# A change to a kernel

A Trainium2 kernel in raw Bass. Each change is traced through the code before it is run; then its result is given, and at the end why.

## The inputs

From the reference program:

~~~python
D_MODEL = 1024
BATCH = 1
SEQ = 1024
DEPTH = 1
PLE_DIM = 256
EPS = 1e-6
GLA_HEADS = 4
GLA_DK = 64
GLA_DV = 128
GLA_RANK = 16
GLA_TAU = 16.0
GLA_CHUNK = 64
GLA_WIDTH = GLA_HEADS * GLA_DV
NSA_HEADS = 8
NSA_KV_HEADS = 2
NSA_GROUP = NSA_HEADS // NSA_KV_HEADS
NSA_DH = 64
NSA_WIDTH = NSA_HEADS * NSA_DH
NSA_KVW = NSA_KV_HEADS * NSA_DH
CMP_LEN = 32
CMP_STRIDE = 16
CMP_HIDDEN = 2 * NSA_DH
SLC_BLOCK = 64
SLC_TOPN = 16
WINDOW = 512
Q_BLOCK = 128
N_BRANCH = 3
ROPE_THETA = 500000.0
ROPE_DIM = NSA_DH // 4
MIX_WIDTH = GLA_WIDTH + NSA_WIDTH
SPLIT_SIZES = [
    GLA_HEADS * GLA_DK,
    GLA_HEADS * GLA_DK,
    GLA_WIDTH,
    GLA_RANK,
    GLA_WIDTH,
    NSA_WIDTH,
    NSA_KVW, NSA_KVW,
    NSA_KVW, NSA_KVW,
    NSA_KVW, NSA_KVW,
    NSA_HEADS * N_BRANCH,
    NSA_WIDTH,
]
IN_WIDTH = int(sum(SPLIT_SIZES))
SPLIT_POINTS = [int(v) for v in np.cumsum(SPLIT_SIZES)[:-1]]
kernel_name = "hymba_gla_nsa_sandwich_ple"
_drawn_inputs = setup_inputs
def setup_inputs(seed: int = 0) -> dict:
    key = jax.random.key(seed)
    ks = jax.random.split(key, 24)
    f32 = jnp.float32
    def nrm(k, shape, scale):
        return jax.random.normal(k, shape, f32) * scale
    def gain(k, shape):
        return 1.0 + 0.01 * jax.random.normal(k, shape, f32)
    L = DEPTH
    return {
        "x": nrm(ks[0], (BATCH, SEQ, D_MODEL), 1.0),
        "p": nrm(ks[1], (DEPTH, BATCH, SEQ, PLE_DIM), 1.0),
        "pre_norm": gain(ks[2], (L, D_MODEL)),
        "w_in": nrm(ks[3], (L, D_MODEL, IN_WIDTH), D_MODEL ** -0.5),
        "gla_a_up": nrm(ks[4], (L, GLA_RANK, GLA_HEADS * GLA_DK), GLA_RANK ** -0.5),
        "gla_a_bias": nrm(ks[5], (L, GLA_HEADS * GLA_DK), 0.1),
        "gla_out_norm": gain(ks[6], (L, GLA_DV)),
        "cmp_pos_k": nrm(ks[7], (L, CMP_LEN, NSA_DH), 0.02),
        "cmp_w1_k": nrm(ks[8], (L, CMP_LEN * NSA_DH, CMP_HIDDEN), (CMP_LEN * NSA_DH) ** -0.5),
        "cmp_w2_k": nrm(ks[9], (L, CMP_HIDDEN, NSA_DH), CMP_HIDDEN ** -0.5),
        "cmp_pos_v": nrm(ks[10], (L, CMP_LEN, NSA_DH), 0.02),
        "cmp_w1_v": nrm(ks[11], (L, CMP_LEN * NSA_DH, CMP_HIDDEN), (CMP_LEN * NSA_DH) ** -0.5),
        "cmp_w2_v": nrm(ks[12], (L, CMP_HIDDEN, NSA_DH), CMP_HIDDEN ** -0.5),
        "w_out": nrm(ks[13], (L, MIX_WIDTH, D_MODEL), MIX_WIDTH ** -0.5),
        "post_norm": gain(ks[14], (L, D_MODEL)),
        "ple_proj": nrm(ks[15], (L, PLE_DIM, D_MODEL), PLE_DIM ** -0.5),
        "ple_gate": nrm(ks[16], (L, D_MODEL, D_MODEL), D_MODEL ** -0.5),
        "ple_norm": gain(ks[17], (L, D_MODEL)),
    }
def setup_inputs(seed=0):
    import zlib
    import numpy as np
    out = dict(_drawn_inputs(seed))
    spreads = {}
    factors = {'pre_norm': 4.432,
     'gla_out_norm': 46.924,
     'cmp_pos_k': 90.107,
     'cmp_pos_v': 157.159,
     'post_norm': 124.55,
     'ple_norm': 200.0,
     'gla_a_bias': 2.776}
    for name, (base, spread) in spreads.items():
        noise = np.random.default_rng([zlib.crc32(name.encode()), seed]).standard_normal(out[name].shape)
        drawn = base * np.exp(spread * noise) if base else spread * noise
        out[name] = __import__('jax').numpy.asarray(drawn.astype(out[name].dtype))
    for name, factor in factors.items():
        out[name] = (out[name] * factor).astype(out[name].dtype)
    return out
~~~

## The kernel

This version passes the check below. Parts that the changes do not touch are left out, as marked.

~~~python
from contextlib import ExitStack
import numpy as np
import concourse.bass as bass
from concourse import mybir
F32 = mybir.dt.float32
F32R = mybir.dt.float32r
BF16 = mybir.dt.bfloat16
U16 = mybir.dt.uint16
U32 = mybir.dt.uint32
ALU = mybir.AluOpType
ACT = mybir.ActivationFunctionType
FREE = mybir.AxisListType.X
P = 128
SEQ, DM = 1024, 1024
NT = SEQ // P
# ... lines 16 to 18 left out
NH, NKV, DH = 8, 2, 64
# ... lines 20 to 28 left out
GQ, GV_, GA, GZ_ = 0, 512, 1024, 1040
# ... lines 30 to 79 left out
def build_program(nc, a):
# ... lines 81 to 108 left out
    GV = sb("gla_v", [P, NT, 512], F32, R3 + 16384)
    KSW = sb("rot_keys", [P, NT, 4, DH], F32, R4)
    AG = sb("gate_rank_T", [P, SEQ], F32, R4 + 8192)
# ... lines 112 to 124 left out
    VS = sb("v_hi_lo", [P, NT, 2, NKV, P], F32R, R5)
# ... lines 126 to 191 left out
    MK = sb("masks", [P, M_END], U16, R6)
# ... lines 193 to 215 left out
    def sem(name):
        return ctx.enter_context(nc.semaphore(name))
# ... lines 218 to 232 left out
    s_pws = sem("pos_products_summed")
    s_cb = sem("pos_bias_summed")
    s_cbr = sem("pos_bias_read")
    s_zm = sem("nsa_gate_made")
    s_gprod = sem("gla_out_gated")
    s_xtr = sem("x_turned")
    s_xhi = sem("xT_hi_made")
    s_xlo = sem("xT_lo_made")
    s_raw = [sem(f"w_raw_in{i}") for i in range(RAW)]
    s_whi = sem("w_hi_made")
    s_wlo = sem("w_lo_made")
    s_wused = sem("w_used")
    s_bank = sem("bank_done")
    s_eva = sem("bank_read_act")
    s_evd = sem("bank_read_dve")
    s_sig = sem("sigmoid_made")
    s_vhi = sem("v_hi_made")
    s_gain = sem("gla_z_gained")
    s_d = sem("dve_chain")
    s_a = sem("act_chain")
    s_cmp = sem("cmp_hidden")
    s_csig = sem("cmp_sigmoid")
    s_ch = sem("cmp_silu")
    s_cout = sem("cmp_out")
    s_cvh = sem("cmp_v_hi")
    s_cend = sem("cmp_end")
    s_mean = sem("pool_mean")
    s_gtr = sem("gates_turned")
    s_gt = sem("gates_read")
    s_dg = sem("diagonal_read")
    s_zero = sem("states_zeroed")
    s_oge = sem("gla_out_copied")
    s_gm = sem("gla_masks_in")
    s_mk = sem("masks_in")
    s_h = sem("x_again_in")
    s_pin = sem("p_in")
    s_gn = sem("gains_in")
    s_soft = sem("softplus_steps")
    s_dec_t = sem("decay_exp_tile")
    s_ddk = sem("decay_diff_k")
    s_la = sem("gla_rank_up")
    s_z = sem("gla_z_made")
    s_sp = sem("gla_softplus")
    s_b = sem("gla_b_made")
    s_dec_d = sem("decay_diff")
    s_dec_e = sem("decay_exp")
    s_dec_x = sem("decay_mul")
    s_dec_q = sem("decay_mul_q")
    s_prod = sem("qk_products")
    s_diag = sem("diagonal")
    s_lv = sem("level_scores")
    s_cp = sem("level_taken")
    s_kdec = sem("k_dec_made")
    s_qdec = sem("q_dec_made")
    s_kt = sem("k_turned")
    s_ktn = sem("k_tok")
    s_ds = sem("state_add")
    s_st = sem("state_new")
    s_o = sem("gla_out")
    s_og = sem("gla_out_read")
    s_orms = sem("gla_rms")
    s_gend = sem("gla_end")
    s_qtr = sem("qk_turned")
    s_qhi = sem("qk_hi")
    s_qlo = sem("qk_lo")
    s_kcopy = [[sem(f"keys_copied_{pair}_{half}") for half in range(2)] for pair in range(2)]
    s_qk = sem("scores")
    s_ttr = sem("scores_masked")
    s_exp = sem("probs")
    s_rg = sem("gate_over_sum")
    s_rcp = sem("sum_inverted")
    s_vcz = sem("vc_zeroed")
    s_cqk = sem("cmp_scores")
    s_csum = sem("cmp_scores_summed")
    s_cmask = sem("cmp_scores_masked")
    s_cmax = sem("cmp_max_made")
    s_csub = sem("cmp_max_taken")
    s_cexp = sem("cmp_probs")
    s_cadd = sem("cmp_probs_summed")
    s_norm = sem("probs_scaled")
    s_normd = sem("probs_scaled_dve")
    s_norma = sem("probs_scaled_act")
    s_pt = sem("probs_turned")
    s_phi = sem("pT_hi_made")
    s_plo = sem("pT_lo_made")
    s_pv = sem("pv_done")
    s_ob = sem("o_half_copied")
    s_oev = sem("o_read")
    s_nend = sem("nsa_tile_end")
    s_mtr = sem("mix_turned")
    s_mhi = sem("mixT_hi")
    s_mlo = sem("mixT_lo")
    s_nhi = sem("nsaT_hi")
    s_nlo = sem("nsaT_lo")
    s_hss = sem("mix_sumsq")
    s_hr = sem("mix_rms")
    s_hh = sem("h_made")
    s_htr = sem("h_turned")
    s_hhi = sem("hT_hi_made")
    s_hlo = sem("hT_lo_made")
    s_ptr = sem("p_turned")
    s_pphi = sem("p_hi_made")
    s_pplo = sem("p_lo_made")
    s_ess = sem("e_sumsq")
    s_er = sem("e_rms")
    s_eo = sem("out_made")
    s_te = sem("last_e_made")
    s_tss = sem("last_sumsq")
    s_tr = sem("last_rms")
    s_to = sem("last_normed")
    s_ty = sem("last_gained")
    s_tf = sem("last_tile_made")
    s_oh = sem("h_stored")
    s_acc = sem("out_added")
    s_out = sem("out_stored")
    plain = {"gv", "nq", "woA", "woB"}
    wide = {"woA", "woB", "pgA", "pgB", "ppA", "ppB"}
    def reader(c, b):
        name = chunks[c][0]
        if name in plain:
            return "A" if b % 2 == 0 else "D"
        return "A" if name in ("pgA", "pgB") else "D"
    order = [(c, b) for c in range(len(chunks)) for b in range(chunks[c][3])]
    read_count = {}
    n_read = {"A": 0, "D": 0}
    for c, b in order:
        e = reader(c, b)
        n_read[e] += 1
        read_count[c, b] = n_read[e]
    def wait_read(eng, c, b):
        eng.wait_ge(s_eva if reader(c, b) == "A" else s_evd, read_count[c, b])
    def wait_chunk_read(eng, c):
        last = {reader(c, b): b for b in range(chunks[c][3])}
        for b in last.values():
            wait_read(eng, c, b)
    piece = [(c, k) for c in range(len(chunks)) for k in range(chunks[c][2])]
    def final_piece(c):
        return chunks[c][2] - (2 if chunks[c][0] in wide else 1)
    def place(c, b):
        col, t = divmod(b, 4)
        return t + 4 * (chunks[c][0][2] == "B"), slice(512 * col, 512 * col + 512)
    used_count = []
    for c, k in piece:
        used_count.append((used_count[-1] if used_count else 0) + (c > 0 and k < final_piece(c)))
    def wait_used(eng, i):
        c, k = piece[i]
        if k < final_piece(c):
            eng.wait_ge(s_wused, used_count[i])
        elif k == chunks[c][2] - 1:
            eng.wait_ge(s_bank, bank0[c + 1])
        else:
            eng.wait_ge(s_bank, bank0[c] + 4)
    def normed(t):
        return TMP[:, t]
    def w_hi(i):
        if i < KD:
            return AGW[:, i, RHI:]
        late = i - (len(piece) - 2)
        return Wh[:, i % SPLIT] if late < 0 else WX[:, late, 0]
    def w_lo(i):
        late = i - (len(piece) - 2)
        return Wl[:, i % SPLIT] if late < 0 else WX[:, late, 1]
    def w_in(i):
        return AGR[:, i] if i < KD else raw[:, i % RAW]
    def wait_loaded(eng, i):
        if i < KD:
            eng.wait_ge(s_ag[[lo <= i < hi for lo, hi in LOADS].index(True)], 48)
        else:
            eng.wait_ge(s_raw[i % RAW], 16 * ((i - KD) // RAW + 1))
    def turned_parts(u):
        lo, hi = GROUPS[min(u // 4, 2)]
        ks = [2 * (u % 4), 2 * (u % 4) + 1] if u < KD else [u - KD]
        return [(k, lo, hi, bank(3 + u % 5)[:, n * 256:n * 256 + (hi - lo) * P]) for n, k in enumerate(ks)]
    def halves(ap, z, first):
        v = ap.rearrange("p c (n z) -> p (c n) z", z=z)
        return v[:, :, 0:z // 2] if first else v[:, :, z // 2:z]
    def level_bank(lev, half, par):
        return 4 * (lev % 3 == 1 or lev == 6) + 2 * half + par
    qorder = ((3, 2, 1, 0, 4, 5, 6, 7), (7, 0, 6, 1, 5, 2, 4, 3))
    EARLY = 4
    TRING, ORING = 2, 2
    steps = [(kv, qt, br) for kv in range(NKV) for qt in qorder[kv] for br in range(3)]
    def head_column(g):
        return (g % 2 * 2 + g // 2) * P
    def span(qt, br):
        if br == 0:
            return 0, NCMP
        n = qt + 1 if br == 1 else min(qt + 1, WT)
        return (qt + 1 - n) * P, n * P
    units = []
    first_unit = []
    for s, (kv, qt, br) in enumerate(steps):
# ... lines 425 to 431 stand in the diff
            event_of[s_, g_] = len(events)
            events.append((s_, g_))
    def masked_count(s, g):
        return sum(1 for t, h in events[:event_of[s, g] + 1] if steps[t][2])
    def turned_width(s):
        return GRP * P if steps[s][2] else 2 * P
    def compressed_count(s):
        return s // 3 + 1
    def bank_pair(s, g):
        return event_of[s, g] % 2 * 2
    def pair_freed(s, g):
        return events[event_of[s, g] - 2] if event_of[s, g] >= 2 else None
    def scores_at(s, g):
        nk = span(*steps[s][1:])[1]
        first = 128 if nk == 640 else 0
        b = bank_pair(s, g)
        return PSUM[:, b:b + 2].rearrange("p a b -> p (a b)")[:, first:first + nk], 512 - first
    def scaled_count(e, s):
        return sum(scaler[br].count(e) for _, _, br in steps[:s + 1])
    stacks = [("k", 0, 0), ("k", 1, 0)] + [("q", h, 0) for h in range(4)] + [("c", 0, 0)] \
        + [("q", 0, 1), ("k", 0, 1), ("q", 1, 1), ("k", 1, 1), ("q", 2, 1), ("q", 3, 1)]
    soon = 10
    stack_bank = [4, 5, 0, 2, 4, 5, 4] + [5, 4, 5] + [1, 3, 1]
# ... lines 455 to 461 stand in the diff
        late = EARLY <= s // 3 < EARLY + 2 and s % 3 == 1
        return first_unit[s - 5 + late]
    def stacks_needed(step):
        kv, qt, br = step
        if qt >= NT // 2:
            return len(stacks)
        need = [("q", 2 * kv + 1, 0), ("c", 0, 0) if br == 0 else ("k", br - 1, 0)]
        return max(stacks.index(x) for x in need) + 1
    def keys_needed(step):
        kv, qt, br = step
        return [(br - 1, half) for half in range(1 + (qt >= NT // 2))] if br else []
    def attention_timeline():
        ops, after = {}, {}
# ... lines 475 to 491 stand in the diff
            ops["gate_z", b] = "V", 690, 0
            after["gate_z", b] = [("gate_end", b)]
            ops["first_mul", b] = "V", 680, 100
            after["first_mul", b] = []
            ops["gate_mul", b] = "V", 680, 0
            after["gate_mul", b] = [("gate_sig", 0), ("gate_z", 3)]
        ops["gate_sig", 0] = "A", 5320, 0
        after["gate_sig", 0] = [("gate_z", 2), ("first_mul", 3)]
        for u, (kind, _, half) in enumerate(stacks):
            before = [v for v in range(u) if stack_bank[v] == stack_bank[u]]
            late = 16 if u >= soon else 0
            ops["stack_turn", u] = "P", {"q": 600, "k": 600, "c": 450}[kind], late
            after["stack_turn", u] = [("stack_lo", v) for v in before[-1:]]
            if u in stack_piece:
                after["stack_turn", u] += [("gate_mm", stack_piece[u])]
            elif half:
                after["stack_turn", u] += [("gate_end", 3), ("gate_z", gate_bank["nzB"].index(stack_bank[u]))]
            ops["stack_hi", u] = "A", {"q": 1200, "k": 600, "c": 280}[kind], late
            after["stack_hi", u] = [("stack_turn", u)]
            ops["stack_lo", u] = "V", {"q": 1390, "k": 690, "c": 290}[kind], late
            after["stack_lo", u] = [("stack_hi", u)]
# ... lines 513 to 522 stand in the diff
            after_pair = lambda f: [] if f is None else [("mask_max", GRP * f[0] + f[1]) if steps[f[0]][2] else ("csum", f[0])]
            reuse = ("turn", buffer_free(s) - 1)
# ... lines 525 to 531 stand in the diff
                    ops[kind, s] = eng, dur, s
                    after[kind, s] = deps + [("gate_mul", 3)] * (s == 3 * EARLY)
# ... lines 534 to 544 stand in the diff
                ops["scale" + e, n] = e if e != "P" else "G", {"V": 0.7, "A": 0.84, "P": 2.5}[e] * nk + {"V": 210, "A": 285, "P": 285}[e], s
                after["scale" + e, n] = [("gates", s)]
            ops["gate", s] = "V", 173, s
            after["gate", s] = [("exponent", GRP * s + GRP - 1)]
            ops["gates", s] = "G", 200, s
            after["gates", s] = [("gate", s)]
        for u, (s, i) in enumerate(units):
            j = s // 3
            few = steps[s][2] == 0
            ops["turn", u] = "P", 380 if few else 600, s
            after["turn", u] = ([("scale" + scaler[steps[s][2]][g], GRP * s + g) for g in range(GRP)]
                                if steps[s][2] else [("cscale", s)]) + [("low", u - TRING), ("stack_lo", soon - 1)]
            ops["high", u] = "A", 384 if few else 597, s
# ... lines 558 to 564 stand in the diff
            after["half", j] = [("values", first_unit[3 * j + 3] - 1), ("output", j - 1)]
            last = j == 2 * NT - 1
            ops["output", j] = "V", 1300 if last else 870, 3 * j + 2
            after["output", j] = [("half", j), ("gate_mul", 3), ("gated", j - 1)]
            if not last:
                ops["gated", j] = "G", 680, 3 * j + 2
                after["gated", j] = [("output", j)]
        ops["gla_rms", 0] = "G", 3400, 2
        after["gla_rms", 0] = []
        for t in range(4, NT):
            ops["gla_gate", t] = "G", 1350, 40
            after["gla_gate", t] = [("gla_rms", 0)]
# ... lines 577 to 585 stand in the diff
            for d in after[op]:
                users[d].append(op)
        rest = {}
        def remaining(op):
            if op not in rest:
                e = ops[op][0]
                rest[op] = ops[op][1] + max([remaining(u) + hand.get(e + ops[u][0], 0) for u in users[op]], default=0)
            return rest[op]
        for op in reversed(list(ops)):
            remaining(op)
# ... lines 596 to 602 stand in the diff
            while heads:
                best = None
                for kind, op in heads.items():
                    if missing[op]:
                        continue
                    eng = ops[op][0]
                    at = max(free.get(eng, 0) - overlap.get(eng, 0), ready[op])
                    key = at + weight * rank[op], at
                    if best is None or key < best[0]:
                        best = key, kind
                (_, at), kind = best
                op = heads.pop(kind)
                eng = ops[op][0]
                free[eng] = end[op] = at + ops[op][1]
                line.append(op)
                for d in frees[op]:
                    pair = ops[d][0] + eng if backwards else eng + ops[d][0]
                    ready[d] = max(ready[d], end[op] + hand.get(pair, 0))
                    missing[d] -= 1
                if queue[kind]:
                    heads[kind] = kind, queue[kind].pop()
            return max(end.values()), end, line
        chance = np.random.default_rng(SEED)
        best = last = lay(False, {op: -rest[op] for op in ops}, 0.002)
        for _ in range(ROUNDS):
            scatter, weights = (0, 500, 1500, 4000)[chance.integers(4)], (0.01, 0.02, 0.05, 0.5)
            seen = last[1] if chance.random() < 0.5 else best[1]
            noise = dict(zip(ops, chance.normal(0, 1, len(ops)) * scatter))
            whole, back, _ = lay(True, {op: noise[op] - seen[op] for op in ops}, weights[chance.integers(4)])
            found = lay(False, {op: whole - back[op] for op in ops}, weights[chance.integers(4)])
            if found[0] < 1.003 * last[0]:
                last = found
            best = min(best, found, key=lambda x: x[0])
        line = best[2]
        return line
    timeline = attention_timeline()
    scaled = {"V": s_normd, "A": s_norma, "P": s_norm}
    def probs(s):
        kv, qt, br = steps[s]
        if br == 2 and s // 3 < EARLY:
            return PSL[:, (s // 3) % 2, :, 512:1024]
        return (PCM, PSL, PWN)[br][:, (s // 3) % 2]
    block = ctx.enter_context(nc.Block())
    @block.sync
    def _(sp):
        sp.dma_start(CT[:], a["consts"]).then_inc(s_const, 16)
        sp.dma_start(gpre[:], a["pre_norm"][0].rearrange("(k p) -> p k", p=P),
                     allow_slow_non_contiguous=True).then_inc(s_const, 16)
        def load_x(t):
            sp.dma_start(XN[:, t], a["x"][0, t * P:(t + 1) * P, :]).then_inc(s_x[t], 16)
        def load_rank_pieces(n):
            lo, hi = LOADS[n]
            rows, w = slice(lo * P, hi * P), a["w_in"][0]
            for at, col, size in ((0, NG_, 32), (32, GA, RANK), (48, NKC, 256)):
                sp.dma_start(AGR[:, lo:hi, at:at + size],
                             w[rows, col:col + size].rearrange("(k p) c -> p k c", p=P)).then_inc(s_ag[n], 16)
        def load_piece(i):
            c, k = piece[i]
            name = chunks[c][0]
            if i >= KD + RAW:
                sp.wait_ge(s_wlo, i - RAW + 1)
            dst, s_in = raw[:, i % RAW], s_raw[i % RAW]
            if name in wide:
                k, half = divmod(k, 2)
            rows = slice(k * P, (k + 1) * P)
            w = a["w_in"][0]
            if name[:2] in ("wo", "pg", "pp"):
                w = {"wo": a["w_out"], "pg": a["ple_gate"], "pp": a["ple_proj"]}[name[:2]][0]
                col = 512 * half
            else:
                col = {"gqk": GQ, "gv": GV_, "kv3": NKS, "nq": NQ_, "gz": GZ_, "nzA": NZ_, "nzB": NZ_}[name]
            sp.dma_start(dst, w[rows, col:col + 512]).then_inc(s_in, 16)
        def even_keys(pair, half):
            cols = slice(half * 512, half * 512 + 512)
            sp.wait_ge(s_qlo, stacks.index(("k", pair, half)) + 1)
            for r in (slice(0, 64), slice(64, 128)):
                sp.dma_start(KT[r, 2 * pair, :, cols].bitcast(F32),
                             KT[0:64, 2 * pair + 1, :, cols].bitcast(F32)).then_inc(s_kcopy[pair][half], 16)
        def odd_keys(pair, half):
            cols = slice(half * 512, half * 512 + 512)
            sp.wait_ge(s_kcopy[pair][half], 32)
            sp.dma_start(KT[0:64, 2 * pair + 1, :, cols].bitcast(F32),
                         KT[64:128, 2 * pair + 1, :, cols].bitcast(F32)).then_inc(s_kcopy[pair][half], 16)
        load_x(0)
        load_x(1)
        for n in range(len(LOADS)):
            load_rank_pieces(n)
        for t in range(2, NT):
            load_x(t)
        sp.wait_ge(s_padz, 1)
        for row in (32, RHI + 32):
            sp.dma_start(GAU[row:row + RANK, :], a["gla_a_up"][0]).then_inc(s_gau, 16)
        sp.dma_start(GBI[:], a["gla_a_bias"][0].rearrange("(c p) -> p c", p=P),
                     allow_slow_non_contiguous=True).then_inc(s_gau, 16)
        for i in range(KD, KD + RAW):
            load_piece(i)
        sp.wait_ge(s_wlo, KD)
        for n, (w1, w2, pe) in enumerate((("cmp_w1_k", "cmp_w2_k", "cmp_pos_k"),
                                          ("cmp_w1_v", "cmp_w2_v", "cmp_pos_v"))):
            for l in range(16):
                sp.dma_start(W1[:, n, l], a[w1][0, l * P:(l + 1) * P, :]).then_inc(s_small, 16)
            sp.dma_start(W2[:, n], a[w2][0]).then_inc(s_small, 16)
            sp.dma_start(PB[:, n], a[pe][0].rearrange("(l a) d -> (a d) l", a=2),
                         allow_slow_non_contiguous=True).then_inc(s_small, 16)
        sp.dma_start(GGN[:], a["gla_out_norm"][0].partition_broadcast(P)).then_inc(s_small, 16)
        for i in range(KD + RAW, piece0[cidx["nzB"]] + RAW):
            load_piece(i)
            if i == piece0[cidx["gqk"]] + 6:
                sp.wait_ge(s_rt, 2)
                sp.dma_start(rrow, RT[0:1, :]).then_inc(s_rst, 16)
            if i == piece0[cidx["nzA"]] + 5:
                sp.wait_ge(s_o, NT)
                sp.wait_ge(s_rst, 16)
                sp.dma_start(RTZ[:], rrow[0].partition_broadcast(P)).then_inc(s_rtz, 16)
            if i == piece0[cidx["gv"]] + 4:
                sp.wait_ge(s_la, 4)
                sp.wait_ge(s_gtr, 1)
                sp.dma_start(GM[:], a["gla_masks"].rearrange("p (l j) -> p l j", j=P)).then_inc(s_gm, 16)
        for kind, n in timeline:
            if kind == "load":
                load_piece(piece0[cidx["nzB"]] + n)
            elif kind == "masks":
                sp.wait_ge(s_qtr, stacks.index(("q", 3, 0)) + 1)
                sp.dma_start(MK[:], a["masks"]).then_inc(s_mk, 16)
            elif kind == "even_keys":
                even_keys(n % 2, n // 2)
            elif kind == "odd_keys":
                odd_keys(n % 2, n // 2)
# ... lines 731 to 755 left out
    def _(pe):
# ... lines 757 to 786 left out
        def rank_up(half, ct):
            pe.matmul(bank(2 * half + ct), GAU[0:RROWS, ct * P:(ct + 1) * P],
                      AG[0:RROWS, half * 512:half * 512 + 512],
# ... lines 790 to 911 left out
        for t in range(NT):
            mm = pe.matmul(bank(6)[:, t * 24:t * 24 + 24], AG[0:RROWS, t * P:(t + 1) * P],
# ... lines 914 to 973 left out
        for t in range(NT - 1):
# ... lines 975 to 980 left out
            for ct in range(2):
                mm = pe.matmul(bank(t)[:, ct * 256:ct * 256 + 256], KTN[:, t, ct * P:(ct + 1) * P],
                               GV[:, t, ct * 256:ct * 256 + 256], start=True, stop=True)
# ... lines 984 to 986 left out
        for t in range(NT):
# ... lines 988 to 990 left out
            for ct in range(2):
                for par in range(2):
                    h = 2 * ct + par
                    mm = pe.matmul(bank(t)[:, h * P:(h + 1) * P], ATT[:, t, h], GV[:, t, h * P:(h + 1) * P],
# ... lines 995 to 1071 left out
        def scores(n):
            s, g = divmod(n, GRP)
            kv, qt, br = steps[s]
            k0, nk = span(qt, br)
            wait_pair(s, g)
            if g == 0:
                pe.wait_ge(s_qlo, stacks_needed(steps[s]))
                for pair, half in keys_needed(steps[s]):
                    if (kv, pair, half) not in keys_there:
                        keys_there.add((kv, pair, half))
                        pe.wait_ge(s_kcopy[pair][half], 48 if kv else 32)
            lhs = QS[:, kv * GRP + g, qt * P:(qt + 1) * P]
            out, cut = scores_at(s, g)
            for c0, c1 in ((0, min(cut, nk)), (cut, nk)):
# ... lines 1086 to 1091 left out
        def turn(u):
            s, i = units[u]
            kv, qt, br = steps[s]
            if i == 0:
                for e in sorted(set(scaler[br])):
                    pe.wait_ge(scaled[e], scaled_count(e, s))
# ... lines 1098 to 1111 left out
        def values(u):
# ... lines 1113 to 1130 left out
            v = VS[:, span(qt, br)[0] // P + i, br - 1, kv]
            pe.matmul(out, v, PTh[:, u % 4], start=False, stop=False)
            pe.matmul(out, v, PTl[:, u % 4], start=False, stop=last).then_inc(s_pv, 1)
        for kind, n in timeline:
            if kind == "score":
                scores(n)
            elif kind == "cscore":
# ... lines 1138 to 1140 left out
            elif kind == "values":
                values(n)
            elif kind == "gate_mm":
# ... lines 1144 to 1207 left out
    def _(act):
# ... lines 1209 to 1245 left out
        for half in range(2):
            act.wait_ge(s_rrow, half + 1)
            act.activation(RT[:, half * 512:half * 512 + 512], bank(6 + half), ACT.Copy).then_inc(s_rt, 1)
        def read_out(c, banks=None):
            name = chunks[c][0]
            for b in banks or range(chunks[c][3]):
                ps, done = bank(b), bank0[c] + b + 1
                mine = reader(c, b) == "A"
                out = None
                if name in plain and mine:
                    act.wait_ge(s_bank, done)
                    scale = st[:, 2, b:b + 1] if name in ("gv", "nq") else 1.0
                    if name == "gv":
                        out = GV[:, b]
# ... lines 1260 to 1266 left out
                elif name == "kv3":
# ... lines 1268 to 1271 left out
                    act.activation(VS[:, b, :, :, 0:DH], v[:, :, 1].rearrange("p r (c d) -> p r c d", c=2),
# ... lines 1273 to 1323 left out
        def gla_outputs():
            for t in range(NT):
                act.wait_ge(s_o, t + 1)
                act.activation(GV[:, t], bank(t), ACT.Copy).then_inc(s_oge, 1)
        def gla_squares(t):
# ... lines 1329 to 1331 left out
            for h in range(GH):
                ins = act.activation(GSQ[:, h], GV[:, t, h * P:(h + 1) * P], ACT.Square,
# ... lines 1334 to 1391 left out
        def exponent(n):
            s, g = divmod(n, GRP)
            kv, qt, br = steps[s]
            nk = span(qt, br)[1]
            act.wait_ge(s_ttr, masked_count(s, g))
            act.activation(probs(s)[:, g, 0:nk], probs(s)[:, g, 0:nk], ACT.Exp, bias=NM[:, n:n + 1],
# ... lines 1398 to 1418 left out
        def scale_act(n):
            s, g = divmod(n, GRP)
            nk = span(*steps[s][1:])[1]
            act.wait_ge(s_rg, s + 1)
            x = probs(s)[:, g, 0:nk]
            act.activation(x, x, ACT.Copy, scale=RG[:, n:n + 1]).then_inc(s_norma, 1)
        for kind, n in timeline:
# ... lines 1426 to 1435 left out
            elif kind == "gate_hi":
# ... lines 1437 to 1487 left out
                act.wait_ge(s_te, 2 * t + half + 1)
                if t >= 2:
                    act.wait_ge(s_tss, 2 * t + half - 3)
                act.activation(SQ[:, t % 2, cols], GATE[:, 4 + t, cols], ACT.Square, scale=DM ** -0.5,
                               accum_out=st2[:, half, 4 + t:5 + t]).then_inc(s_tss, 1)
    @block.gpsimd
    def _(pool):
        def inverse_rms(mean_eps, out, total, n, width, done):
            pool.tensor_scalar(mean_eps, total, 1.0 / n, EPS, ALU.mult, ALU.add).then_inc(s_mean, 1)
            mean_count[0] += 1
            pool.wait_ge(s_mean, mean_count[0])
            pool.tensor_tensor(out, mean_eps, CT[:, C_HALF:C_HALF + 1].to_broadcast([P, width]),
                               ALU.pow).then_inc(done, 1)
        mean_count = [0]
        pool.wait_ge(s_const, 32)
        def x_rms(group):
            ts = slice(4 * group, 4 * group + 4)
            pool.wait_ge(s_a, sum(t < ts.stop for t in SUM_ACT))
            pool.wait_ge(s_ssq_d, sum(t < ts.stop for t in SUM_DVE))
            inverse_rms(st[:, 1, ts], st[:, 2, ts], st[:, 0, ts], DM, 4, s_rms)
        def split_lo(i):
            c, k = piece[i]
            w = chunks[c][4]
            pool.wait_ge(s_whi, i + 1)
            if i < KD:
                pool.tensor_tensor(AGW[:, i, 0:48], AGR[:, i, 0:48], AGW[:, i, RHI:RROWS].bitcast(F32), ALU.subtract)
                pool.tensor_tensor(AGL[:, i], AGR[:, i, 48:304], AGW[:, i, RROWS:].bitcast(F32),
                                   ALU.subtract).then_inc(s_wlo, 1)
                return
            pool.tensor_tensor(w_lo(i)[:, 0:w], w_in(i)[:, 0:w],
                               w_hi(i)[:, 0:w].bitcast(F32), ALU.subtract).then_inc(s_wlo, 1)
        def decay_keys(lev):
            z, x = LEVELS[lev], XB[lev % 3]
            pool.wait_ge(s_dec_e, lev + 1)
            pool.tensor_tensor(halves(x, z, True), halves(x, z, True), halves(GQK[:, 2:4], z, True),
                               ALU.mult).then_inc(s_dec_x, 1)
        def gla_rms(half):
            ts = slice(4 * GH * half, 4 * GH * half + 4 * GH)
            pool.wait_ge(s_og, 4 * half + 4)
            inverse_rms(GSS[:, 1, ts], GSS[:, 2, ts], GSS[:, 0, ts], GDV, 4 * GH, s_orms)
        def gate_gla(t):
            z = GZ[:, t].rearrange("p (h d) -> p h d", h=GH)
            r = GSS[:, 2, t * GH:t * GH + GH].unsqueeze(2).to_broadcast([P, GH, GDV])
            pool.wait_ge(s_orms, 2)
            pool.wait_ge(s_gprod, t + 1)
            pool.tensor_tensor(z, z, r, ALU.mult).then_inc(s_gend, 1)
        decayed = {("gv", 4): 0, ("gv", 5): 1, ("gv", 6): 2, ("kv3", 4): 3, ("kv3", 5): 4, ("kv3", 6): 5,
                   ("nq", 3): 6}
        for i in range(piece0[cidx["nzB"]] + 2):
            split_lo(i)
            if i == KD - 1:
                x_rms(0)
                x_rms(1)
            c, k = piece[i]
            if (chunks[c][0], k) in decayed:
                decay_keys(decayed[chunks[c][0], k])
            if chunks[c][0] == "nzA" and k == 3:
                gla_rms(0)
        def compressed_mask(s):
            qt = steps[s][1]
            x, m0 = probs(s)[:, :, 0:NCMP], M_CMP + 7 * 8 - 8 * qt
            pool.wait_ge(s_csum, compressed_count(s))
            if s == 0:
                pool.wait_ge(s_mk, 16)
            pool.tensor_tensor(x, x, MK[:, m0:m0 + NCMP].bitcast(BF16).unsqueeze(1).to_broadcast([P, GRP, NCMP]),
                               ALU.add).then_inc(s_cmask, 1)
        def compressed_less_max(s):
            x = probs(s)[:, :, 0:NCMP]
            pool.wait_ge(s_cmax, compressed_count(s))
            pool.tensor_tensor(x, x, CMX[:, (s // 3) % 2].unsqueeze(2).to_broadcast([P, GRP, NCMP]),
                               ALU.subtract).then_inc(s_csub, 1)
        def gates(s):
            kv, qt, br = steps[s]
            n = slice(GRP * s, GRP * s + GRP)
            pool.wait_ge(s_rcp, s + 1)
            pool.tensor_tensor(RG[:, n], RG[:, n], GT[:, qt, kv * GRP:(kv + 1) * GRP, br], ALU.mult).then_inc(s_rg, 1)
        def compressed_scale(s):
            x = probs(s)[:, :, 0:NCMP]
            pool.wait_ge(s_rg, s + 1)
            pool.tensor_tensor(x, x, RG[:, GRP * s:GRP * s + GRP].unsqueeze(2).to_broadcast([P, GRP, NCMP]),
                               ALU.mult).then_inc(s_norm, 1)
        def scale_pool(n):
            s, g = divmod(n, GRP)
            nk = span(*steps[s][1:])[1]
            pool.wait_ge(s_rg, s + 1)
            pool.tensor_scalar(probs(s)[:, g, 0:nk], probs(s)[:, g, 0:nk], RG[:, n:n + 1], None,
                               ALU.mult).then_inc(s_norm, 1)
        def gated_output(j):
            kv, qt, _ = steps[3 * j]
            z = NZ[:, 2 * kv:2 * kv + 2, qt * P:(qt + 1) * P]
            pool.wait_ge(s_oev, j + 1)
            if j == 0:
                pool.wait_ge(s_zm, 8)
            pool.tensor_tensor(z, z, OT[:], ALU.mult).then_inc(s_nend, 1)
        for kind, n in timeline:
            if kind == "gate_lo":
                split_lo(piece0[cidx["nzB"]] + n)
            elif kind == "gla_rms":
                gla_rms(1)
            elif kind == "gla_gate":
                gate_gla(n)
            elif kind == "cmask":
                compressed_mask(n)
            elif kind == "csub":
                compressed_less_max(n)
            elif kind == "gated":
                gated_output(n)
            elif kind == "gates":
                gates(n)
            elif kind == "cscale":
                compressed_scale(n)
            elif kind == "scaleP":
                scale_pool(n)
        for i in range(piece0[cidx["woA"]], len(piece)):
            split_lo(i)
            for name, stats, total, n, done in (("woB", st, s_hss, 4, s_hr), ("pgA", st, s_hss, 8, s_hr),
                                                ("pgB", st2, s_ess, 4, s_er)):
                if i == piece0[cidx[name]] + 5:
                    pool.wait_ge(total, n)
                    ts = slice(n - 4, n)
                    inverse_rms(stats[:, 1, ts], stats[:, 2, ts], stats[:, 0, ts], DM, 4, done)
        def last_rms(t):
            ts = slice(4 + t, 5 + t)
            pool.wait_ge(s_tss, 2 * t + 2)
            pool.tensor_scalar(st2[:, 1, ts], st2[:, 0, ts], st2[:, 1, ts], EPS, ALU.add, ALU.add).then_inc(s_mean, 1)
            mean_count[0] += 1
            pool.wait_ge(s_mean, mean_count[0])
            pool.tensor_tensor(st2[:, 2, ts], st2[:, 1, ts], CT[:, C_HALF:C_HALF + 1], ALU.pow).then_inc(s_tr, 1)
        def add_last(t):
            pool.wait_ge(s_to, t + 1)
            pool.wait_ge(s_oh, 16 * 2)
            pool.dma_start(a["out"][0, (4 + t) * P:(5 + t) * P, :], normed(t)[:], accum_op=ALU.add).then_inc(s_acc, 16)
        last_rms(0)
        last_rms(1)
        add_last(0)
        last_rms(2)
        add_last(1)
        last_rms(3)
    @block.vector
    def _(dve):
        chain = [0]
        def link(ins):
            chain[0] += 1
            ins.then_inc(s_d, 1)
            dve.wait_ge(s_d, chain[0])
        dve.wait_ge(s_const, 32)
        def sum_squares(n):
            t = SUM_DVE[n]
            dve.wait_ge(s_x[t], 16)
            if n:
                dve.wait_ge(s_ssq_d, n)
            dve.tensor_tensor_reduce(DUMP[:, 1], XN[:, t], XN[:, t], 1.0, 0.0,
                                     ALU.mult, ALU.add, st[:, 0, t:t + 1]).then_inc(s_ssq_d, 1)
        def take_lo(u):
            dve.wait_ge(s_xhi, u + 1)
            for k, lo, hi, ps in turned_parts(u):
                cols = slice(lo * P, hi * P)
                ins = dve.scalar_tensor_tensor(XTl[:, k, cols], ps, gpre[:, k:k + 1], XTh[:, k, cols].bitcast(F32),
                                               ALU.mult, ALU.subtract)
            ins.then_inc(s_xlo, 1)
        def rms_diagonal(half):
# ... lines 1649 to 1665 left out
        def read_out(c, banks=None):
            name = chunks[c][0]
            for b in banks or range(chunks[c][3]):
# ... lines 1669 to 1672 left out
                if name in plain:
                    dve.wait_ge(s_bank, done)
                    if name in ("gv", "nq"):
                        out = GV[:, b] if name == "gv" else NQ[:, b].rearrange("p h d -> p (h d)")
# ... lines 1677 to 1685 left out
                elif name == "kv3":
                    dve.wait_ge(s_vhi, b + 1)
                    v = ps.rearrange("p (r w c) -> p r w c", r=2, w=2)[:, :, 1]
                    for r in range(2):
                        ins = dve.scalar_tensor_tensor(VS[:, b, r, :, DH:P], v[:, r].rearrange("p (c d) -> p c d", c=2),
                                                       st[:, 2, b:b + 1], VS[:, b, r, :, 0:DH].bitcast(F32),
                                                       ALU.mult, ALU.subtract)
                    ins.then_inc(s_evd, 1)
                elif name == "ag":
# ... lines 1695 to 1698 left out
                    if m == 0:
                        dve.tensor_tensor(AG[0:RROWS, cols], ps[0:RROWS], RT[0:RROWS, cols],
                                          ALU.mult).then_inc(s_evd, 1)
                        continue
                    for kv in range(NKV):
                        r, blocks = slice(64 * kv, 64 * kv + 64), slice(half * 32, half * 32 + 32)
                        token = [x.rearrange("p (i e a) -> p a e i", e=CSTR // 2, a=2) for x in (ps[r], RT[r, cols])]
                        for odd in range(2):
                            ins = dve.tensor_tensor(DC[64 * odd:64 * odd + 64, m - 1, :, kv, blocks],
                                                    token[0][:, odd], token[1][:, odd], ALU.mult)
# ... lines 1709 to 1880 left out
        for t in range(NT):
            dve.wait_ge(s_oge, t + 1)
            dve.wait_ge(s_gain, t + 1)
            dve.tensor_tensor(GZ[:, t], GZ[:, t], GV[:, t], ALU.mult).then_inc(s_gprod, 1)
# ... lines 1885 to 1940 left out
        def mask_max(n):
            s, g = divmod(n, GRP)
            kv, qt, br = steps[s]
            nk = span(qt, br)[1]
            m0 = {1: SEQ - nk, 2: M_WIN + WT * P - nk}[br]
# ... lines 1946 to 1950 left out
            dve.tensor_tensor_reduce(probs(s)[:, g, 0:nk], scores_at(s, g)[0], MK[:, m0:m0 + nk].bitcast(BF16),
# ... lines 1952 to 1963 left out
        def scale_dve(n):
            s, g = divmod(n, GRP)
            nk = span(*steps[s][1:])[1]
            dve.wait_ge(s_rg, s + 1)
            x = probs(s)[:, g, 0:nk]
            dve.tensor_scalar(x, x, RG[:, n:n + 1], None, ALU.mult).then_inc(s_normd, 1)
# ... lines 1970 to 1991 left out
        for kind, n in timeline:
            if kind == "mask_max":
                mask_max(n)
            elif kind == "csum":
# ... lines 1996 to 2084 left out
def kernel(**inputs):
# ... lines 2086 to 2092 left out
    named["consts"], named["masks"], named["gla_masks"] = shape_constants()
# ... lines 2094 to 2100 left out
~~~

## The check

Each version is built for the chip and then run in the instruction-level simulator with its race detector on. The run must end, and the outputs must be finite and agree with the reference within bounds. A version can fail by a data race, a semaphore race, a deadlock, NaN or inf, wrong values, a read of memory that it has not written, or a refusal by the build. The simulator fills memory that was never written with NaN and refuses most reads of bytes that still belong to an earlier tile.

## Change 1, to the kernel above

~~~diff
--- before.py
+++ after.py
@@ -425,7 +425,7 @@
         first_unit.append(len(units))
         units += [(s, i) for i in range(-(-span(qt, br)[1] // P))]
     first_unit.append(len(units))
-    scaler = ("P", "APAP", "VPAP")
+    scaler = ("P", "APPP", "PPAP")
     events, event_of = [], {}
     for s_, (kv_, qt_, br_) in enumerate(steps):
         for g_ in range(GRP if br_ else 1):
@@ -455,7 +455,7 @@
     stack_piece = {7: 1, 8: 3, 9: 3}
     gate_bank = {"nzA": (1, 3, 0, 2), "nzB": (6, 7, 1, 3)}
     WHOLE = 5
-    ROUNDS, SEED = 300, 1
+    ROUNDS, SEED = 300, 2
     def buffer_free(s):
         if s < 6:
             return 0
@@ -475,17 +475,21 @@
         for k in range(KD):
             if k >= 2:
                 ops["gate_hi", k] = "A", 630, 5
-                after["gate_hi", k] = [("gate_mm", k - 3), ("load", k)]
+                after["gate_hi", k] = [("gate_mm", k - 3), ("load_in", k)]
                 ops["gate_lo", k] = "G", 1310, 0
                 after["gate_lo", k] = [("gate_hi", k)]
             if k < WHOLE:
                 ops["gate_mm", k] = "P", 2880, 5
                 after["gate_mm", k] = [("gate_lo", k)]
             if k >= RAW:
-                ops["load", k] = f"load {k}", 3000, 0
+                ops["load", k] = "S", 380, 0
                 after["load", k] = [("gate_lo", k - RAW)]
-        ops["masks", 0] = "masks", 4500, 0
+                ops["load_in", k] = f"load {k}", 2600, 0
+                after["load_in", k] = [("load", k)]
+        ops["masks", 0] = "S", 380, 0
         after["masks", 0] = [("stack_turn", stacks.index(("q", 3, 0)))]
+        ops["masks_in", 0] = "masks", 5800, 0
+        after["masks_in", 0] = [("masks", 0)]
         for b in range(4):
             ops["gate_end", b] = "P", 680 * (KD - WHOLE) + 160, 5
             after["gate_end", b] = [("gate_lo", KD - 1)]
@@ -513,10 +517,14 @@
             if kind == "k":
                 pair = stacks[u][1]
                 n = 2 * half + pair
-                ops["even_keys", n] = f"even keys {n}", 3800, late
+                ops["even_keys", n] = "S", 1350, late
                 after["even_keys", n] = [("stack_lo", u)]
-                ops["odd_keys", n] = f"odd keys {n}", 2800, late
-                after["odd_keys", n] = [("even_keys", n)]
+                ops["even_in", n] = f"even keys {n}", 2700, late
+                after["even_in", n] = [("even_keys", n)]
+                ops["odd_keys", n] = "S", 650, late
+                after["odd_keys", n] = [("even_in", n)]
+                ops["odd_in", n] = f"odd keys {n}", 2200, late
+                after["odd_in", n] = [("odd_keys", n)]
         for s, step in enumerate(steps):
             nk = span(*step[1:])[1]
             freed = pair_freed(s, 0)
@@ -525,7 +533,7 @@
             if step[2] == 0:
                 ops["cscore", s] = "P", 600, s
                 after["cscore", s] = after_pair(freed) + [("stack_lo", stacks_needed(step) - 1)]
-                for kind, eng, dur, *deps in (("csum", "V", 680, ("cscore", s), reuse), ("cmask", "G", 670, ("csum", s), ("masks", 0)),
+                for kind, eng, dur, *deps in (("csum", "V", 680, ("cscore", s), reuse), ("cmask", "G", 670, ("csum", s), ("masks_in", 0)),
                                               ("cmax", "V", 400, ("cmask", s)), ("csub", "G", 610, ("cmax", s)),
                                               ("cexp", "A", 410, ("csub", s)), ("gate", "V", 620, ("cexp", s)),
                                               ("gates", "G", 200, ("gate", s)), ("cscale", "G", 610, ("gates", s))):
@@ -534,11 +542,11 @@
                 continue
             for g in range(GRP):
                 n = GRP * s + g
-                ops["score", n] = "P", 0.86 * nk + 290, s
+                ops["score", n] = "P", 0.89 * nk + 168, s
                 after["score", n] = after_pair(pair_freed(s, g)) + [("stack_lo", stacks_needed(step) - 1)] \
-                    + [("odd_keys" if step[0] else "even_keys", 2 * half + pair) for pair, half in keys_needed(step)]
+                    + [("odd_in" if step[0] else "even_in", 2 * half + pair) for pair, half in keys_needed(step)]
                 ops["mask_max", n] = "V", 1.04 * nk + 158, s
-                after["mask_max", n] = [("score", n), reuse, ("masks", 0)]
+                after["mask_max", n] = [("score", n), reuse, ("masks_in", 0)]
                 ops["exponent", n] = "A", 0.845 * nk + 375, s
                 after["exponent", n] = [("mask_max", n)]
                 e = scaler[step[2]][g]
@@ -558,7 +566,7 @@
             after["high", u] = [("turn", u), ("values", u - 4)] + [("gate_lo", KD - 1) if u < 3 else ("gate_end", 3)] * (u < 4)
             ops["low", u] = "V", 418 if few else 686, s
             after["low", u] = [("high", u)] + [("gate_end", 3)] * (u < 4)
-            ops["values", u] = "P", 690, s
+            ops["values", u] = "P", 625, s
             after["values", u] = [("low", u), ("output", j - ORING), ("gate_z", j if j < ORING else 3)]
         for j in range(2 * NT):
             ops["half", j] = "A", 600, 3 * j + 2
@@ -577,9 +585,9 @@
         kinds = ["gla_rms", "gla_gate", "values", "half", "output", "gated", "low", "high", "turn", "gate", "gates", "cmax", "cexp", "csub", "cmask", "cscale", "scaleV", "scaleA", "scaleP",
                  "exponent", "csum", "mask_max", "cscore", "score", "gate_z", "gate_mul", "first_mul", "gate_sig", "stack_lo", "stack_hi", "stack_turn",
                  "gate_lo", "gate_hi", "gate_mm", "gate_end",
-                 "load", "masks", "even_keys", "odd_keys"]
+                 "load", "load_in", "masks", "masks_in", "even_keys", "even_in", "odd_keys", "odd_in", "wo_in"]
         overlap = {"P": 162, "V": 83, "A": 103, "G": 28}
-        hand = {"PV": 37, "PA": 36, "VP": 55, "AP": 55, "GP": 80, "AV": 32, "VA": 35, "VG": 80, "AG": 80, "GV": 60, "GA": 60}
+        hand = {"PV": 37, "PA": 36, "VP": 55, "AP": 55, "GP": 80, "AV": 32, "VA": 35, "VG": 80, "AG": 80, "GV": 60, "GA": 60, "GS": 60, "VS": 60, "PS": 60}
         after = {op: [d for d in after[op] if d in ops] for op in ops}
         users = {op: [] for op in ops}
         for op in ops:
@@ -596,7 +604,7 @@
         def lay(backwards, rank, weight):
             needs, frees = (users, after) if backwards else (after, users)
             queue = {k: sorted((n for kind, n in ops if kind == k), reverse=not backwards) for k in kinds}
-            free = {} if backwards else {"V": 2600, "A": 4200}
+            free = {} if backwards else {"V": 700, "A": 1300, "G": 400, "S": 400}
             missing, ready = {op: len(needs[op]) for op in ops}, dict.fromkeys(ops, 0)
             end, line = {}, []
             heads = {kind: (kind, queue[kind].pop()) for kind in kinds if queue[kind]}
~~~

### Trace

1. The hunks in order.
 - `scaler` goes from `("P", "APAP", "VPAP")` to `("P", "APPP", "PPAP")`. This touches `probs(s)`, `RG`, `s_norm`, `s_norma` and `s_normd`.
 - `SEED` goes from 1 to 2, so the searched `timeline` changes on every engine.
 - `load` and `masks` become short ops on an engine "S", followed by the model-only ops `load_in` and `masks_in`.
 - `even_keys` and `odd_keys` also move to "S", with `even_in` and `odd_in` behind them.
 - The mask and key dependencies of `cmask`, `score` and `mask_max` are renamed, and the durations of `score` and `values` change.
 - `kinds`, `hand` and `free` gain entries, `wo_in` among them.

2. Do the new op names break the layout? `queue` is built for each name in `kinds`, and `load_in`, `masks_in`, `even_in` and `odd_in` are all listed. `wo_in` has no op in the printed lines. Its head is skipped by `for kind in kinds if queue[kind]`, so an empty list is never popped. `scaleV` now has an empty queue and goes the same way. Engine strings such as "load 5" are looked up with `hand.get(..., 0)` and `free.get(eng, 0)`, so no key is missing.

3. Do the model ops emit anything? The engine loops select by kind. The SP branches are `load`, `masks`, `even_keys` and `odd_keys`. The printed pool branches name none of the `_in` kinds, nor do the printed PE, Activation and Vector branches. The rest of those chains is left out. The new ops only place other ops.

4. Can the SP order deadlock? The list gets an op only when `missing[op]` is 0, so it is a topological order of `after`.
 - `load_piece(i)` waits for `s_wlo >= i - RAW + 1`, and `after["load", k]` holds `gate_lo k-RAW`.
 - `even_keys` waits for `s_qlo`, modelled by `stack_lo u`.
 - `odd_keys` waits for `s_kcopy >= 32`, modelled by `even_in`, which follows `even_keys`.
 - `masks` waits for `s_qtr` at (q,3,0), modelled by its `stack_turn`.
 - Each real SP wait is met by an op placed earlier or, for the first two loads, by Pool's `split_lo` calls before the timeline. `best = min(...)` always keeps a forward layout, since `found` comes from `lay(False, ...)`.

5. Key copies. Pair 0, half 0: two DMAs of 16 reach 32, then the odd copy reaches 48. The odd copy is issued only after 32, so a kv 0 score waiting for 32 cannot be released by it. A kv 1 score waits for 48, which is all three. The Trainium skill says that only a DMA's full count shows its data has landed, and each of these waits asks for the full total of the copies it is meant to cover. The renamed dependencies, `odd_in` when `step[0]` is nonzero and `even_in` otherwise, match those waits.

6. Masks. `cmask` at s == 0 waits for `s_mk >= 16`, and later `cmask` ops follow it on Pool. The waits inside `mask_max` are left out. The diff does not touch that function, and its modelled dependency is only renamed.

7. The new scaling split, counted by hand. Step 0: P 1. Step 1 (`APPP`): P 3, A 1. Step 2 (`PPAP`): P 3, A 1. So `scaled_count("P", ·)` is 1, 4, 7, 8, 11, 14, and A is 0, 1, 2, 2, 3, 4. The last step, 47, gives P 7·16 = 112 and A 32. `compressed_scale` raises `s_norm` once and each `scale_pool` once, so the totals agree. The op name uses `scaler[step[2]][g]`, the same string that `turn` reads through `set(scaler[br])`. No step asks for V, so the never-raised `s_normd` is not waited on in `turn`.

8. Is each moved scale legal and ordered? `scale_pool` is a `tensor_scalar` on SBUF probabilities with a [P,1] scalar, the form already used for g = 1. It touches no PSUM. Slice g = 2 and window g = 0 are new to Pool. `s_rg >= s+1` comes from `gates(s)`, which waits for `s_rcp`. In the model, `gate` follows exponent GRP·s+3, the last of the step. Its printed wait is left out, but the divisor needs all four sums, whoever scales later. RG is indexed per n, so no slot is reused.

9. Does removing the Vector scales drop an order that others used? `scale_dve` held only the wait on `s_rg`. The next write of a probability buffer is modelled behind `turn(buffer_free(s)-1)`, and that turn waits for all scales of its step. CMX parity repeats after 6 steps, while `csum` waits on turns past that older step, which follow `csub`. No printed reader relied on the removed wait.

10. `s_norm` is raised by two kinds, `cscale` and `scaleP`, yet `turn` only counts. Could Pool run `cscale(3)` before the last `scaleP` of step 2? Then `s_norm` would reach 7 one scale early, and PE would read `probs(2)` while Pool writes it. No edge in `after` forbids that order: `cscale(3)` needs only `gates(3)`.

11. How likely is that inversion? `gates` is one kind with a sorted queue, so all `scaleP` of step 2 are ready before `gates(3)` is placed. At that moment both heads have the same `at`, and rank decides. `turn u` depends on `low u-TRING`, so the remaining chain from step 2 is longer than from step 3, and its scales rank first. With the initial `-rest` order there is no inversion. In the rounds, `rank = whole - back[op]`, and the backward pass has noise up to 4000 at weight 0.5, so a short early step could be swapped. Three long Pool scales (640 keys: 1885 each) make a longer backlog where this could occur. The old strings had the same opening with two scales. Whether seed 2 picks such a line cannot be read off by hand.

12. The opposite swap, `scaleP(s+1)` before `cscale(s)`, is subject to the same rank rule. Between two groups of `scaleP` the queue is sorted, and on A only `scaleA` raises `s_norma`.

13. PSUM under the new order. For qt < 4, `nk <= 512`, so scores use only banks 0 and 2, while the late stacks sit in 1 and 3 and the gate results in 6, 7, 1 and 3. For qt ≥ 4, `stacks_needed` is all 13, so banks 1 and 3 have been read by `stack_lo`. Bank pairs follow `event_of` and `wait_pair`, independent of the search.

14. Weighing. Counts, operands, key copies and SP order close. The riskiest new access is Pool's scale of a third head, read by `turn`. The line that guards it is `pe.wait_ge(scaled[e], scaled_count(e, s))`, sound as long as Pool keeps step order, which readiness and rank favour. The forecast is a pass. If it fails, the likeliest way is a race on `probs` from a swapped `cscale`.

Verdict before the run: it passes the check (chance of passing: 77 in 100).

### Result

The version failed with a data race.

~~~text
RaceCondition: Single-core race (core 0)
READ(p_slc_116) without proper synchronization with prior op WRITE(p_slc_116) which is Pool instruction #146, but this READ is only synchronized with Pool instructions through #144.
Prior Instruction I-7778 :  PL TensorScalarPtr wait:S[gate_over_sum]>=12 out=[dt.float32@p_slc_116_set+7680:[[8192, 128], [1, 128]]] in=[dt.float32@p_slc_116_set+7680:[[8192, 128], [1, 128]], dt.float32@gate_over_sum_87_set+47:[[192, 128], [1, 1]]] op0=AluOpType.mult reverse0=False op1=AluOpType.bypass reverse1=False apply_transpose=False is_tensor_scalar_addr=False is_scalar_tensor_tensor=False is_tensor_tensor_scan=False negate_second_output=False  update:S[probs_scaled]++1
Current Instruction I-3055 :  PE Matmult out=[dt.float32@psum_set+2944:[[4096, 128], [1, 128]]] in=[dt.float32@consts_78_set:[[301, 128], [1, 128]], dt.float32@p_slc_116_set+7680:[[8192, 128], [1, 128]]] start_tensor_calc=True stop_tensor_calc=True is_transpose=True tile_size=(128, 128) tile_position=(0, 0)  update:S[probs_turned]++1
~~~

## Trying a fix

Step 10 found it, one round later: head 47 (`gate_over_sum` 12, column 47) is step 11's last Pool scale. PE waits for `probs_scaled` 28; `cscale(12)` supplies one, so Pool #144 satisfies it before #146. A separate compressed semaphore makes both counts independent of Pool order.

~~~diff
--- before.py
+++ after.py
@@ -311,4 +311,5 @@
     s_cadd = sem("cmp_probs_summed")
     s_norm = sem("probs_scaled")
+    s_cnorm = sem("cmp_probs_scaled")
     s_normd = sem("probs_scaled_dve")
     s_norma = sem("probs_scaled_act")
@@ -426,5 +427,5 @@
         units += [(s, i) for i in range(-(-span(qt, br)[1] // P))]
     first_unit.append(len(units))
-    scaler = ("P", "APPP", "PPAP")
+    scaler = ("C", "APPP", "PPAP")
     events, event_of = [], {}
     for s_, (kv_, qt_, br_) in enumerate(steps):
@@ -645,5 +646,5 @@
         return line
     timeline = attention_timeline()
-    scaled = {"V": s_normd, "A": s_norma, "P": s_norm}
+    scaled = {"V": s_normd, "A": s_norma, "P": s_norm, "C": s_cnorm}
     def probs(s):
         kv, qt, br = steps[s]
@@ -1574,5 +1575,5 @@
             pool.wait_ge(s_rg, s + 1)
             pool.tensor_tensor(x, x, RG[:, GRP * s:GRP * s + GRP].unsqueeze(2).to_broadcast([P, GRP, NCMP]),
-                               ALU.mult).then_inc(s_norm, 1)
+                               ALU.mult).then_inc(s_cnorm, 1)
         def scale_pool(n):
             s, g = divmod(n, GRP)
~~~

Each semaphore is now raised by one kind whose queue is sorted, so step 11 waits for 24 head scales, head 47 included, and step 12 for five compressed scales. The layout never reads `scaler[0]` in printed lines, so the timeline should stay. The risks are one more semaphore, a left-out wait on `s_norm` with the old total, and another fault of the new order that the first one hid. Chance of passing: 84 in 100.

The patched version passed the check.

The run confirms that the race is gone and no other fault showed; a chip was not tried. The patch cures the fault and keeps the new split, the seed and the free order of the two kinds, at the price of one semaphore. "One round later" is wrong: `cscale(12)` against step 11 is three rounds after step 10's `cscale(3)` against step 2. "independent of Pool order" goes too far: each count still needs step order within its kind, which the sorted queues give. Whether a left-out line waits on `s_norm` is not shown.

## Why change 1 failed

The rule comes from the code: where all increments are of the same size, as the +1s here are, a count proves the writes it stands for only if each increment that it does not count comes after the wait or after the increments that it counts. `scaled_count` assumes step order across both kinds, and no edge in `after` fixed it. Before the change only the order found by the search protected these lines. The Trainium skill, "Trainium Architecture — The Big Picture", says engines synchronize only through semaphores, so on a chip PE could transpose unscaled probabilities (not run).

The trace in hindsight. Step 10 asked the right question and found that no edge forbids the order. Step 11 then weighed it by rank, and step 14 closed it on likelihood: "readiness and rank favour". A rank is a preference in a noisy search of 300 rounds. It does not order a count wait. Step 11 itself admitted that noise could swap a step and that seed 2 could not be read by hand, so the fault stood open and should have led the verdict.

Two of step 11's grounds are also wrong. When `gates(3)` has just been placed, the heads do not have the same `at`: `cscale(3)` is ready at its end, while a waiting `scaleP` may start 28 earlier by `overlap`. And the chain argument does not carry to step 11 of the run, whose qt is 0 and which has one unit: `turn u` depends on `low u-TRING`, with `TRING` 2, so the next turn, which `cscale(12)` feeds, does not depend on head 47.

Step 12 dismissed the mirror swap on the same rank rule; the shared `s_norm` left that one open too. Step 7 said the totals agree, which holds at the end, while `scaled_count` is used at every step and needs the order as well.

The kernel before the change has the same shared semaphore, with two Pool scales per wide step and seed 1. The change altered both of these, and also the modelled durations, dependencies and starting times that the search uses. The patched version does not forbid either swap in the timeline; it makes both harmless to the waits in `turn`, since neither kind's increment can stand in for the other's.

To carry over. When a change re-seeds or reweights a searched instruction order, list every semaphore raised by more than one kind of op. For each wait on it, check that every increment the wait does not count is ordered after the wait or after the increments it does count, by a dependency edge or another fixed order and not by a rank.
